# A change to a kernel

A Trainium2 kernel in raw Bass. Each change is traced through the code before it is run; then its result is given, and at the end why.

## The inputs

From the reference program:

~~~python
D_MODEL = 2048
BATCH = 1
SEQ = 256
DEPTH = 1
DEC_BATCH = 8
DEC_SEQ = 8
PAST_LEN = 2048
PAGE_SIZE = 128
N_META = 16
MIX_WIDTH = D_MODEL
GLA_WIDTH = MIX_WIDTH // 2
GLA_HEADS = 4
GLA_DV = GLA_WIDTH // GLA_HEADS
GLA_DK = GLA_DV // 2
GLA_KEY_WIDTH = GLA_HEADS * GLA_DK
GLA_RANK = 16
GLA_GATE_NORM = 16.0
GLA_CHUNK = 64
S5_WIDTH = MIX_WIDTH - GLA_WIDTH
S5_GROUP = 16
S5_GROUPS = S5_WIDTH // S5_GROUP
S5_STATE = 64
N_GROUPS = 4
EXPERTS_PER_GROUP = 8
N_EXPERTS = N_GROUPS * EXPERTS_PER_GROUP
EXPERT_HIDDEN = D_MODEL // 4
TOP_K = 2
EXPERT_BLOCK = 128
EPS = 1e-6
IN_COLS = 2 * GLA_KEY_WIDTH + 2 * GLA_WIDTH + GLA_RANK + S5_WIDTH
kernel_name = 'hymba_gla_s5_hmoe_step'
~~~

The reference program's inputs, by name, type and shape:

~~~text
x_prompt: float32 [1, 256, 2048]
x_sample: float32 [8, 8, 2048]
state_gla: float32 [1, 8, 4, 128, 256]
state_s5_re: float32 [1, 8, 64, 64]
state_s5_im: float32 [1, 8, 64, 64]
meta: float32 [16, 2048]
g_mix: float32 [1, 2048]
w_in: float32 [1, 2048, 4112]
w_gk2: float32 [1, 16, 512]
b_gk: float32 [1, 512]
g_gla: float32 [1, 4, 256]
lam_re: float32 [1, 64, 64]
lam_im: float32 [1, 64, 64]
log_dt: float32 [1, 64]
s5_b_re: float32 [1, 64, 64, 16]
s5_b_im: float32 [1, 64, 64, 16]
s5_c_re: float32 [1, 64, 16, 64]
s5_c_im: float32 [1, 64, 16, 64]
d_skip: float32 [1, 64, 16]
w_glu: float32 [1, 1024, 1024]
b_glu: float32 [1, 1024]
w_out: float32 [1, 2048, 2048]
g_ffn: float32 [1, 2048]
w_rg: float32 [1, 2048, 4]
b_rg: float32 [1, 4]
w_re: float32 [1, 4, 2048, 8]
b_re: float32 [1, 4, 8]
w_gate: float32 [1, 32, 2048, 512]
w_up: float32 [1, 32, 2048, 512]
w_down: float32 [1, 32, 512, 2048]
g_final: float32 [2048]
~~~

## The kernel

This version passes the check below. Parts that the changes do not touch are left out, as marked.

~~~python
import math
from contextlib import ExitStack
import concourse.bass as bass
from concourse import mybir
F32 = mybir.dt.float32
I32 = mybir.dt.int32
U32 = mybir.dt.uint32
BF16 = mybir.dt.bfloat16
ALU = mybir.AluOpType
ACT = mybir.ActivationFunctionType
AX = mybir.AxisListType
D = 2048
KT = D // 128
N_META, SEQ, NSEQ, DSEQ = 16, 256, 8, 8
NPRE = N_META + SEQ
NS = NSEQ * DSEQ
T = NPRE + NS
TO = SEQ + NS
XT_ROWS = T // 3
H, DK, DV = 4, 128, 256
RANK = 16
G, P, GC = 64, 64, 16
NJ = G * P // 128
CL = 32
NCP = (NPRE + CL - 1) // CL
PADT = NCP * CL - NPRE
NCS = NS // CL
NCH = NCP + NCS
SPC = CL // DSEQ
NG, EPG, NE, HID = 4, 8, 32, 512
CAP = 32
EPR = 4
SLOTS = EPR * CAP
NA = 2 * TO
NOVF = (NA - 1) // (CAP + 1)
NROUND = NE // EPR
GPAD = 8
NL = GPAD + NE
NOP = (NOVF + EPR - 1) // EPR
EPS = 1e-6
OFF_Q, OFF_K, OFF_V, OFF_R, OFF_A, OFF_U = 0, 512, 1024, 2048, 3072, 3088
MAGIC = 1.5 * 2.0 ** 23
# ... lines 43 to 45 left out
BIG = 3.0e38
NO_ROW = 4096
ARENA = 53188
TILES = ([("u", c) for c in range(8)] + [("a", 0)] + [("q", h) for h in range(4)] + [("k", h) for h in range(4)]
         + [("v", m) for m in range(8)] + [("r", m) for m in range(3)] + [("gk", h) for h in range(4)]
         + [("r", m) for m in range(3, 8)] + [("glu", c) for c in range(8)])
TIDX = {t: i for i, t in enumerate(TILES)}
CHUNKS = ([("u", i) for i in range(4)] + [("q", i) for i in range(2)] + [("k", i) for i in range(2)]
          + [("v", i) for i in range(4)] + [("r", i) for i in range(4)] + [("glu", i) for i in range(4)]
          + [("out", i) for i in range(8)])
CIDX = {c: i for i, c in enumerate(CHUNKS)}
COL0 = {"u": OFF_U, "q": OFF_Q, "k": OFF_K, "v": OFF_V, "r": OFF_R}
GLA_FRONT = [2 * TIDX[("r", 5)] + c for c in range(6)] + [2 * TIDX[("glu", c)] for c in range(5)]
GLA_BACK = [f + 1 for f in GLA_FRONT]
PAD_B_TILE, PAD_C_TILE = 3, 6
def s5_half_steps():
    return [2 * PAD_C_TILE - 1 + (j * 20) // 16 for j in range(NJ)]
class Steps:
    def __init__(self, eng, sem):
        self.eng, self.sem, self.n = eng, sem, 0
    def __call__(self, ins):
        ins.then_inc(self.sem, 1)
        self.n += 1
    def sync(self):
        if self.n:
            self.eng.wait_ge(self.sem, self.n)
class Region:
    def __init__(self, arena, start, size):
        self.arena, self.at, self.end = arena, start, start + size
    def take(self, *shape, parts=128):
        n = int(math.prod(shape))
        a = self.arena[0:parts, self.at:self.at + n]
        self.at += n
        assert self.at <= self.end, (self.at, self.end)
        if len(shape) == 1:
            return a
        names = "abcd"[:len(shape)]
        return a.rearrange(f"p ({' '.join(names)}) -> p {' '.join(names)}", **dict(zip(names[1:], shape[1:])))
def bc(ap, axis, n):
    shape = list(ap.shape)
    assert shape[axis] == 1
    shape[axis] = n
    return ap.broadcast_to(shape)
def build(nc, A):
    ctx = ExitStack()
    with ctx:
        def sem(name):
            return ctx.enter_context(nc.semaphore(name))
        arena = ctx.enter_context(nc.sbuf_tensor("arena", [128, ARENA], F32))
        ps = ctx.enter_context(nc.psum_tensor("ps", [128, 8, 512], F32))
        SIZE_A, SIZE_B, SIZE_C, SIZE_D = 24576, 8192, 5120, 12288
# ... lines 97 to 101 left out
        E = ra.take(2, 2, 4 * T)
        E = [E[:, b].rearrange("p r (j t) -> p r j t", j=4) for b in range(2)]
# ... lines 104 to 153 left out
        HT = r.take(4, CAP)
# ... lines 155 to 181 left out
        S = r.take(H, DV)
        BT = r.take(2, 8, 128)
        CT = r.take(2, 8, 128)
# ... lines 185 to 198 left out
        r = Region(arena, at_x, ARENA - at_x)
        ident = r.take(128)
        cmaskP = r.take(128)
        hmask = r.take(H)
# ... lines 203 to 317 left out
        wout_done = sem("wout_done")
        h_added = sem("h_added")
# ... lines 320 to 370 left out
        HALF = s5_half_steps()
        LATE = [HALF[j + 3] if j + 3 < NJ else HALF[-1] + 2 * (j + 4 - NJ) for j in range(NJ)]
        bu_at = {h: [j for j in range(NJ) if HALF[j] == h] for h in range(2 * len(TILES))}
        y_at = {h: [j for j in range(NJ) if LATE[j] == h] for h in range(2 * len(TILES))}
        TB = ((2, 3, 5, 6), (4, 7, 4, 7))
        YB = (4, 7)
        XB = (2, 3, 5, 6)
        OB = ((0, 1, 4), (5, 6, 7))
        FB = (5, 7)
        TR = [128, 128, 64]
        BU = [(2, 3), (5, 6)]
        (LR, LI, LDT, DT, X, TH, N_, R_, T1, T2, CARG, MAG, SI, CO, ABR, ABI, DEN, RDEN, FR, FI) = range(20)
        def pr(i):
            return prm[:, i, :]
        def st_count(c):
            return 2 * min(c, NCP) + 2 * SPC * max(c - NCP, 0)
        def h_last(ap):
            return ap[:, :, NPRE - 1:T:DSEQ]
        hn_rows = nc.dram_tensor("hn_rows", (TO, D), F32, kind="Internal").ap()
        def gate_up(i):
            return ps[:, 1, 256 * (i % 2):256 * (i % 2) + 256].rearrange("p (k x t) -> p k x t", k=4, x=2)
        block = ctx.enter_context(nc.Block())
        def chunk_view(ap):
            return ap.rearrange("p h i -> p (h i)")
# ... lines 395 to 496 left out
        def _(pool):
            gp = nc.gpsimd
            st = Steps(pool, pool_steps)
            def keep(ap, pattern, base, mult, count=masks_made):
                st.sync()
                return gp.affine_select(out=ap, in_=ap, compare_op=ALU.is_ge, fill=0.0, base=base,
                                        pattern=pattern, channel_multiplier=mult)
            st(gp.memset(ident, 1.0))
            st(keep(ident, [[-1, 128]], 0, 1))
            st.sync()
            keep(ident, [[1, 128]], 0, -1).then_inc(ident_made, 1)
            for m, w in ((cmaskP, CL), (cmaskS, DSEQ)):
                st(gp.memset(m, 1.0))
# ... lines 510 to 542 left out
            def mul(o, a, b):
                st(gp.tensor_tensor(o, a, b, ALU.mult))
            def add(o, a, b):
                st(gp.tensor_tensor(o, a, b, ALU.add))
            def sub(o, a, b):
                st(gp.tensor_tensor(o, a, b, ALU.subtract))
# ... lines 549 to 622 left out
            def cmul(o, a, e, w):
                t = [x[:, 0:NJ * w].rearrange("p (j w) -> p j w", w=w) for x in tw]
                er, ei = (bc(x.unsqueeze(2), 2, w) for x in e)
                st.sync()
                mul(t[0], a[0], er)
                mul(t[1], a[1], ei)
                mul(t[2], a[0], ei)
                mul(t[3], a[1], er)
                st.sync()
                sub(o[0], t[0], t[1])
                add(o[1], t[2], t[3])
            def cols(tab, a, b):
                return tab[:, 0, :, a:b], tab[:, 1, :, a:b]
# ... lines 636 to 715 left out
            for x in range(2):
                st(gp.tensor_tensor(fold2[:, x], ident[:, 2 * CAP * x:2 * CAP * x + CAP],
                                    ident[:, 2 * CAP * x + CAP:2 * CAP * x + 2 * CAP], ALU.add))
            st(gp.tensor_copy(slotL.rearrange("p (x s) -> p x s", x=4), bc(sloti[:, SLOTS - CAP:SLOTS].unsqueeze(1), 1, 4)))
            st(gp.tensor_scalar(slotq, slotp, float(SLOTS * (NROUND - 1)), None, ALU.add))
# ... lines 721 to 765 left out
        def _(act):
# ... lines 767 to 774 left out
            def load_table(func):
                st.sync()
                st(sc.activation(warm, ident[0:1, 0:1], func))
            load_table(ACT.Sqrt)
            def square(t):
                act.wait_ge(x_loaded[t], (32, 16, 32)[t])
                ejunk = arena[0:XT_ROWS, D * t:D * t + D]
                sc.activation(ejunk, xr[:, t, :], ACT.Square, accum_out=xss[0:XT_ROWS, 0, t:t + 1]).then_inc(xn_sq, 1)
            def root(t):
                act.wait_ge(xn_mean, t + 1)
                sc.activation(xss[0:XT_ROWS, 0, t:t + 1], xss[0:XT_ROWS, 0, t:t + 1], ACT.Sqrt).then_inc(xn_sqrt, 1)
# ... lines 786 to 806 left out
            def turn_copies(k):
                dst = (BT, CT)[k]
                for i in range(4):
                    act.wait_ge(pad_turned, 4 * k + i + 1)
                    out = dst[:, i // 2, 4 * (i % 2):4 * (i % 2) + 4, :].rearrange("p c x -> p (c x)")
                    sc.activation(out, ps[:, TB[k][i], :], ACT.Copy).then_inc((bt_ready, ct_ready)[k], 1)
            def decay(j):
                if j == 0:
                    act.wait_ge(trig_ready, 3)
                    act.wait_ge(masks_made, 1)
                if j >= 2:
                    act.wait_ge(scanned, 2 * (j - 1))
                sc.activation(dec[j % 2], s5mask, ACT.Copy, scale=prm[:, MAG, j:j + 1]).then_inc(dec_ready, 1)
            def keep_last(j):
                act.wait_ge(rotated, 2 * (j + 1))
                sc.activation(hl[:, :, :, j], h_last(Q1[j % 2]), ACT.Copy).then_inc(hl_saved, 1)
# ... lines 823 to 869 left out
            def copy_v(c):
                act.wait_ge(front_done, c + 1)
                if c >= 2:
                    act.wait_ge(st_done, st_count(c - 1))
                sc.activation(Vn[c % 2], ps[:, 4, 0:DV], ACT.Copy).then_inc(v_copied, 1)
            def read_o(c):
                if c >= 1:
                    act.wait_ge(o_done, c)
                    st(sc.activation(junk, ps[:, 6, 0:DV], ACT.Square, accum_out=gss[:, c - 1:c]))
                    sc.activation(o_all[:, c - 1, :], ps[:, 6, 0:DV], ACT.Copy).then_inc(o_read, 1)
            def scale_o(chunks):
                for c in chunks:
                    sc.activation(o_all[:, c, :], o_all[:, c, :], ACT.Copy, scale=gss[:, 16 + c:17 + c]).then_inc(o_scaled, 1)
# ... lines 883 to 955 left out
            def x_parts(m):
                for i in (0, 2):
                    act.wait_ge(x_turned, 4 * m + i + 1)
                    sc.activation(xT[:, 4 * i:4 * i + 4].rearrange("p k t -> p (k t)"), ps[:, 2, :], ACT.Copy)\
                        .then_inc(xT_a, 1)
# ... lines 961 to 979 left out
            def token_root(t):
                act.wait_ge(last_added, 2 * (t + 1))
                sc.activation(hn[0:TR[t], t, :], hrow[0:TR[t], t, :], ACT.Square, accum_out=ssum[0:TR[t], 8 + t:9 + t])\
                  .then_inc(fin_rstd[t], 1)
                act.wait_ge(fin_ss[t], 1)
                sc.activation(ssum[0:TR[t], 8 + t:9 + t], ssum[0:TR[t], 8 + t:9 + t], ACT.Sqrt).then_inc(fin_rstd[t], 1)
# ... lines 986 to 994 left out
            sc.activation(hsel, ps[:, 6, :], ACT.Copy).then_inc(hsel_copied, 1)
            expert(m_last, 3, None, True)
            load_table(ACT.Sqrt)
            act.wait_ge(yq_ready, 1)
# ... lines 999 to 1003 left out
        def _(dve):
            ve = nc.vector
            st = Steps(dve, dve_steps)
            def root_inverse(t):
                v = xss[0:XT_ROWS, 0, t:t + 1]
                dve.wait_ge(xn_sq, t + 1)
                ve.tensor_scalar(v, v, 1.0 / D, EPS, ALU.mult, ALU.add).then_inc(xn_mean, 1)
                dve.wait_ge(xn_sqrt, t + 1)
                ve.reciprocal(xss[0:XT_ROWS, 1, t:t + 1], v).then_inc(xn_rstd, 1)
            def scale(t):
                dve.wait_ge(xn_rstd, t + 1)
                ve.tensor_scalar(xr[:, t, :], xr[:, t, :], xss[0:XT_ROWS, 1, t:t + 1], None, ALU.mult).then_inc(xn_scaled[t], 1)
# ... lines 1016 to 1090 left out
            def read_y(c):
                dve.wait_ge(h_used, 4 * (c + 1))
                dve.wait_ge(vec_ready, 1)
                ve.scalar_tensor_tensor(out=zT[:, c, :], in0=uT[:, c, N_META:T], scalar=dsk[:, c:c + 1],
                                        in1=ps[:, YB[c % 2], 0:TO], op0=ALU.mult, op1=ALU.add).then_inc(y_read, 1)
# ... lines 1096 to 1105 left out
            def flat(x):
                return x.rearrange("p c h i -> p (c h i)")
# ... lines 1108 to 1179 left out
            def gate_s5(c):
                dve.wait_ge(proj_read, TIDX[("glu", c)] + 1)
                dve.wait_ge(z_ready, 1)
                ve.tensor_tensor(mixT[:, 8 + c, :], glu_t[c % 2], zT[:, c, :], ALU.mult).then_inc(mix_s5, 1)
# ... lines 1184 to 1336 left out
            def to_diagonals():
                for t in range(3):
                    for k in range(4):
                        src = (destf, ewt)[k // 2][0:TR[t], t, k % 2:k % 2 + 1]
                        ve.tensor_scalar(diag[0:TR[t], t, k, 0:TR[t]], ident[0:TR[t], 0:TR[t]], src, None, ALU.mult)\
                            .then_inc(diag_ready, 1)
            def spread_copies():
                for i, dst in enumerate((slotB, ewtB)):
                    dve.wait_ge(spread_done, i + 1)
                    ve.tensor_copy(dst, ps[:, 4 + 2 * i:6 + 2 * i, 0:TO]).then_inc(spread_copied, 1)
# ... lines 1347 to 1362 left out
            def add_part(m, i, last=False):
                t, j = i // 2, i % 2
                b_ = 2 if last and j else 4
                dve.wait_ge(sc_done, 6 * m + i + 1)
                d_ = hrow[0:TR[t], t, 1024 * j:1024 * j + 1024]
                ve.tensor_tensor(d_, d_, ps[0:TR[t], b_:b_ + 2, :].rearrange("p b c -> p (b c)"), ALU.add)\
                    .then_inc(last_added if last else sc_added, 1)
# ... lines 1370 to 1405 left out
            def x_parts(m):
                for i in (1, 3):
                    dve.wait_ge(x_turned, 4 * m + i + 1)
                    ve.tensor_copy(xT[:, 4 * i:4 * i + 4].rearrange("p k t -> p (k t)"), ps[:, 3, :]).then_inc(xT_b, 1)
            def select(m):
                dve.wait_ge(p_ready, 3 * m)
                ve.tensor_scalar(slot, slot, float(SLOTS), None, ALU.add).then_inc(p_step, 1)
                dve.wait_ge(p_step, m)
                for t in range(3):
                    ve.tensor_scalar(Psel[:, t], slot, destf[:, t, 0:1], None, ALU.is_equal).then_inc(p_half, 1)
                dve.wait_ge(p_half, 3 * m + 3)
                for t in range(3):
                    ve.scalar_tensor_tensor(out=Psel[:, t], in0=slot, scalar=destf[:, t, 1:2], in1=Psel[:, t],
                                            op0=ALU.is_equal, op1=ALU.add).then_inc(p_ready, 1)
# ... lines 1420 to 1443 left out
            def last_norm(t):
                rr = slice(0, TR[t])
                x_ = ssum[rr, 8 + t:9 + t]
                dve.wait_ge(fin_rstd[t], 1)
                ve.tensor_scalar(x_, x_, 1.0 / D, EPS, ALU.mult, ALU.add).then_inc(fin_ss[t], 1)
                dve.wait_ge(fin_rstd[t], 2)
                ve.reciprocal(ssum[rr, 12 + t:13 + t], x_).then_inc(fin_ss[t], 1)
                dve.wait_ge(fin_ss[t], 2)
                ve.scalar_tensor_tensor(out=hn[rr, t, :], in0=hrow[rr, t, :], scalar=ssum[rr, 12 + t:13 + t],
                                        in1=gfin[rr], op0=ALU.mult, op1=ALU.mult).then_inc(fin_ready, 1)
# ... lines 1454 to 1467 left out
            n = EPR * m_last + (EPR - 1)
            add_part(m_last, 0, True)
            add_part(m_last, 1, True)
            add_part(m_last, 2, True)
            last_norm(0)
            add_part(m_last, 3, True)
            add_part(m_last, 4, True)
            last_norm(1)
            add_part(m_last, 5, True)
            dve.wait_ge(rows_named, NROUND + 1)
            ve.tensor_copy(wq, ps[:, 1, 1:2]).then_inc(wq_ready, 1)
# ... lines 1479 to 1495 left out
            dve.wait_ge(wq_ready, 1)
            dve.wait_ge(weights_used, 12 * (n + 1))
            ve.scalar_tensor_tensor(out=yq, in0=ps[:, 7, :], scalar=wq, in1=hsel, op0=ALU.mult, op1=ALU.add)\
                .then_inc(yq_ready, 1)
            dve.wait_ge(yq_folded, 1)
            ve.tensor_scalar(ssq[:, 1:2], ps[:, 1, 2:3], 1.0 / D, EPS, ALU.mult, ALU.add).then_inc(yq_root, 1)
            dve.wait_ge(yq_root, 2)
            ve.reciprocal(ssq[:, 2:3], ssq[:, 1:2]).then_inc(yq_root, 1)
            dve.wait_ge(yq_root, 3)
            dve.wait_ge(yq_ss, 1)
            dve.wait_ge(gfinX_loaded, 64)
            ve.scalar_tensor_tensor(out=yq, in0=yq, scalar=ssq[:, 2:3], in1=gfinX, op0=ALU.mult, op1=ALU.mult)\
                .then_inc(yq_final, 1)
        @block.tensor
        def _(pe):
            te = nc.tensor
            pe.wait_ge(ident_made, 1)
            pe.wait_ge(lam_loaded, 32)
            for r_ in range(2):
                te.transpose(ps[:, 4, NJ * r_:NJ * r_ + NJ], lam_ld[:, r_, :], ident[0:NJ, 0:NJ])
            pe.wait_ge(ldt_spread, 1)
            te.transpose(ps[:, 4, 2 * NJ:3 * NJ], ldt_x.rearrange("j g p -> j (g p)"), ident[0:NJ, 0:NJ])
            pe.wait_ge(vec_loaded, 64)
            te.transpose(ps[:, 4, 3 * NJ:3 * NJ + 28], vec_ld, ident[0:28, 0:28]).then_inc(prm_turned, 1)
            for n in range(12):
                t, g = n // 4, n % 4
                pe.wait_ge(xn_scaled[t], 1)
                if n >= 4:
                    pe.wait_ge(xn_ready, n - 3)
                for k in range(4):
                    mm = te.transpose(ps[:, XB[n % 4], XT_ROWS * k:XT_ROWS * k + XT_ROWS],
                                      xr[:, t, 4 * g + k:D:KT], ident[0:XT_ROWS, 0:XT_ROWS])
                mm.then_inc(xn_turned, 1)
                if n == 11:
                    pe.wait_ge(s5_loaded, 16 * 6)
                    for m in range(4):
                        mm = te.transpose(ps[:, 7, 128 * m:128 * m + 128], st_ld[:, m, :], ident)
                    mm.then_inc(prm_turned, 1)
            pe.wait_ge(xn_ready, 12)
            def turn_pad(k):
                pe.wait_ge(pad_ready, k + 1)
                if k == 1:
                    pe.wait_ge(bt_ready, 4)
                for i in range(4):
                    if k == 1 and i >= 2:
                        pe.wait_ge(ct_ready, i - 1)
                    for x in range(4):
                        mm = te.transpose(ps[:, TB[k][i], 128 * x:128 * x + 128], pad[:, i // 2, 4 * (i % 2) + x, :], ident)
                    mm.then_inc(pad_turned, 1)
            def s5_in(j):
                c, q = j // 4, j % 4
                rows = slice(32 * q, 32 * q + 32)
                pe.wait_ge(proj_read, c + 1)
                if j == 0:
                    pe.wait_ge(bt_ready, 4)
                if j >= 2:
                    pe.wait_ge(bu_read, j - 1)
                for r_ in range(2):
                    te.matmul(ps[:, BU[j % 2][r_], 0:T], BT[rows, r_, c, :], uT[rows, c, :], start=True, stop=True)\
                      .then_inc(bu_done, 1)
            def s5_out(j):
                c, q = j // 4, j % 4
                cols_ = slice(32 * q, 32 * q + 32)
                pe.wait_ge(rotated, 2 * (j + 1))
                if j == 0:
                    pe.wait_ge(ct_ready, 4)
                if q == 0 and c >= 2:
                    pe.wait_ge(y_read, c - 1)
                for r_ in range(2):
                    mm = te.matmul(ps[cols_, YB[c % 2], 0:TO], CT[:, r_, c, cols_], Q1[j % 2][:, r_, N_META:T],
                                   start=(r_ == 0), stop=(r_ == 1))
                mm.then_inc(h_used, 1)
            def gla_front(c):
                f = FB[c % 2]
                if c == 0:
                    pe.wait_ge(gates_ready, 3)
                    pe.wait_ge(y_read, 8)
                    pe.wait_ge(masks_made, 2)
                if c >= 1:
                    pe.wait_ge(v_copied, c)
                if c >= 2:
                    pe.wait_ge(front_ready, 2 * (c - 1))
                for hf in range(2):
                    te.transpose(ps[:, 4, 128 * hf:128 * hf + 128], vT[:, hf, c, :], ident)
                te.transpose(ps[:, f, 256:384], chunk_view(kT[:, c]), ident)
                te.matmul(ps[:, f, 384:512], chunk_view(en[:, c]), chunk_view(qT[:, c]), start=True, stop=True)\
                  .then_inc(front_done, 1)
            def gla_back(c):
                sample = c >= NCP
                pe.wait_ge(v_copied, c + 1)
                pe.wait_ge(front_ready, 2 * (c + 1))
                if c >= 2:
                    pe.wait_ge(o_read, c - 1)
                if c >= 1:
                    pe.wait_ge(st_added, 2 * st_count(c))
                if sample:
                    pe.wait_ge(ss_loaded[c - NCP], 16 * SPC)
                if c:
                    te.matmul(ps[:, 6, 0:DV], PTm[c % 2], Vn[c % 2], start=True, stop=False, skip_group_check=True)
                    for s_ in range(SPC if sample else 1):
                        for h_ in range(H):
                            rows = slice(CL * h_, CL * h_ + CL)
                            lhs = qexp[:, h_, s_, :] if sample else qT[:, c, h_, :]
                            rhs = sstate[c - NCP][:, s_, h_] if sample else S[:, h_]
                            last = s_ == (SPC if sample else 1) - 1
                            mm = te.matmul(ps[rows, 6, 0:DV], lhs, rhs, start=False, stop=last, skip_group_check=True)
                    mm.then_inc(o_done, 1)
                n = 2 * SPC if sample else 2
                for i in range(n):
                    if i >= 2:
                        pe.wait_ge(st_added, 2 * (st_count(c) + i - 1))
                    for x in range(2):
                        if sample:
                            m = (2 * (i % 2) + x) * SPC + i // 2
                        else:
                            m = 2 * i + x
                        mm = te.matmul(ps[:, 2 + i % 2, 256 * x:256 * x + 256], Kexp[:, m, :], Vn[c % 2],
                                       start=True, stop=True)
                    mm.then_inc(st_done, 1)
            def gla_half(h_):
                for c in range(NCH):
                    if GLA_BACK[c] == h_:
                        gla_back(c)
                    if GLA_FRONT[c] == h_:
                        gla_front(c)
            for p, (kind, i) in enumerate(TILES):
                if p == PAD_B_TILE:
                    turn_pad(0)
                if p == PAD_C_TILE:
                    turn_pad(1)
                gla_half(2 * p)
                if p >= 2:
                    pe.wait_ge(proj_read, p - 1)
                n = CIDX[(kind, i // 2)] if kind in ("u", "q", "k", "v", "r", "glu") else None
                if n is not None and i % 2 == 0:
                    pe.wait_ge(ring_loaded[n % 2], 16 * (n // 2 + 1))
                if kind == "glu" and i == 0:
                    pe.wait_ge(z_ready, 1)
                if kind in ("a", "gk"):
                    pe.wait_ge(small_loaded, 2 * 16)
                kt = 8 if kind == "glu" else 1 if kind == "gk" else KT
                if kind == "gk":
                    pe.wait_ge(proj_read, TIDX[("a", 0)] + 1)
                for k in range(kt):
                    if k == (kt // 2 if kt > 1 else 0):
                        for j in bu_at[2 * p + 1]:
                            s5_in(j)
                        for j in y_at[2 * p + 1]:
                            s5_out(j)
                        gla_half(2 * p + 1)
                    if k == 0:
                        for j in bu_at[2 * p]:
                            s5_in(j)
                        for j in y_at[2 * p]:
                            s5_out(j)
                    out = ps[:, p % 2, 0:T]
                    if kind == "a":
                        mm = te.matmul(ps[0:RANK, p % 2, 0:T], wa[:, k, :], xnT[:, k, :], start=(k == 0), stop=(k == kt - 1))
                    elif kind == "gk":
                        mm = te.matmul(out, wgk[:, DK * i:DK * i + DK], aT, start=True, stop=True)
                    else:
                        w = ring[n % 2][:, 0:256 * kt].rearrange("p (k n) -> p k n", n=256)[:, k, 128 * (i % 2):128 * (i % 2) + 128]
                        x = zT[:, k, :] if kind == "glu" else xnT[:, k, N_META:T] if kind == "r" else xnT[:, k, :]
                        o = out if kind not in ("r", "glu") else out[:, 0:TO]
                        mm = te.matmul(o, w, x, start=(k == 0), stop=(k == kt - 1))
                mm.then_inc(proj_done, 1)
            pe.wait_ge(hl_saved, NJ)
            pe.wait_ge(st_added, 2 * st_count(NCH))
            for r_ in range(2):
                te.transpose(ps[0:NJ, 2 + r_, 0:128], hl[:, r_, 0, :], ident)
                for m in range(2):
                    mm = te.transpose(ps[:, 2 + r_, 128 + 128 * m:256 + 128 * m],
                                      hl[:, r_, 1 + 4 * m:5 + 4 * m, :].rearrange("p s j -> p (s j)"), ident)
                mm.then_inc(hl_turned, 1)
            pe.wait_ge(hl_copied, 2)
            for c in range(NCH - 1):
                pe.wait_ge(o_scaled, c + 1)
                for hf in range(2):
                    n = 2 * c + hf
                    if n >= 4:
                        pe.wait_ge(mix_gla, n - 3)
                    te.transpose(ps[:, XB[n % 4], 0:128], o_all[:, c, 128 * hf:128 * hf + 128], ident).then_inc(o_turned, 1)
            pe.wait_ge(mix_s5, 8)
            pe.wait_ge(mix_gla, 2 * (NCH - 1))
            for i in range(8):
                n = CIDX[("out", i)]
                pe.wait_ge(ring_loaded[n % 2], 16 * (n // 2 + 1))
                w = ring[n % 2].rearrange("p (k n) -> p k n", n=256)
                for t in range(3):
                    if i >= 2:
                        pe.wait_ge(h_added, 3 * (i - 2) + t + 1)
                    for m in range(16):
                        if t < 2:
                            mm = te.matmul(ps[:, OB[i % 2][t], 0:256], mixT[:, m, 128 * t:128 * t + 128], w[:, m, :],
                                           start=(m == 0), stop=(m == 15))
                        else:
                            for x in range(2):
                                mm = te.matmul(ps[NS * x:NS * x + NS, OB[i % 2][t], 0:128], mixT[:, m, SEQ:TO],
                                               w[:, m, 128 * x:128 * x + 128], start=(m == 0), stop=(m == 15))
                    mm.then_inc(wout_done, 1)
            pe.wait_ge(h_added, 24)
            for n in range(12):
                t, g_ = n // 4, n % 4
                pe.wait_ge(hn_ready, t + 1)
                if n >= 4:
                    pe.wait_ge(hnT_ready, n - 3)
                for k in range(4):
                    mm = te.transpose(ps[:, XB[n % 4], TR[t] * k:TR[t] * k + TR[t]], hn[0:TR[t], t, 4 * g_ + k:D:KT],
                                      ident[0:TR[t], 0:TR[t]])
                mm.then_inc(hn_turned, 1)
            pe.wait_ge(hnT_ready, 12)
            for k in range(KT):
                mm = te.matmul(ps[64 * (k % 2):64 * (k % 2) + NL, 7, 0:TO], Wr[:, k, :], hnT[:, k, :],
                               start=(k < 2), stop=(k >= KT - 2))
            mm.then_inc(logits_done, 1)
            pe.wait_ge(logitsT_ready, 2)
            for t in range(3):
                mm = te.transpose(ps[0:TR[t], 4, NL * t:NL * t + NL], logT[:, 0, 128 * t:128 * t + TR[t]], ident[0:NL, 0:NL])
            mm.then_inc(logits_turned, 1)
            pe.wait_ge(m_ready, 1)
            for t in range(4):
                for t2 in range(min(t + 1, 3)):
                    mm = te.matmul(ps[:, 4, NE * t:NE * t + NE], (tri16 if t2 == t else ones16)[0:TR[t2]], M01[0:TR[t2], t2, :],
                                   start=(t2 == 0), stop=(t2 == min(t, 2)))
            mm.then_inc(rank_done, 1)
            def gather(m, quarters=range(4), sel=0):
                pe.wait_ge(p_ready, 3 * (sel + 1))
                for i in quarters:
                    if i == 2:
                        pe.wait_ge(xT_a, 2 * m + 1)
                    if i == 3:
                        pe.wait_ge(xT_b, 2 * m + 1)
                    for k in range(4):
                        for t in range(3):
                            mm = te.matmul(ps[:, 2 + i % 2, SLOTS * k:SLOTS * (k + 1)], hn[:, t, 4 * i + k:D:KT],
                                           Psel[:, t, :], start=(t == 0), stop=(t == 2))
                    mm.then_inc(x_turned, 1)
            def name_first_rows():
                pe.wait_ge(p_ready, 3)
                for t in range(3):
                    te.matmul(ps[:, 3, 0:1], Psel[0:TR[t], t, :], tokf[0:TR[t], t:t + 1], start=(t == 0), stop=False)
                pe.wait_ge(p_half, 3)
                for t in range(3):
                    mm = te.matmul(ps[:, 3, 0:1], Psel2[0:TR[t], t, :], tokf[0:TR[t], t:t + 1], start=False, stop=(t == 2))
                mm.then_inc(rows_named, 1)
            def name_rows(m):
                pe.wait_ge(p_ready, 3 * (m + 1))
                for t in range(3):
                    mm = te.matmul(ps[:, 3, 0:1], Psel[0:TR[t], t, :], tokf[0:TR[t], t:t + 1], start=(t == 0), stop=(t == 2))
                mm.then_inc(rows_named, 1)
            def turn_rows(m, loads=None, quarters=range(4)):
                first = isinstance(m, int) and m == 0
                pe.wait_ge(rows_loaded, 16 * (m + 1) if loads is None else 16 * (loads + 1))
                for i in quarters:
                    if i == 2:
                        pe.wait_ge(xT_a, 2 * m + 1)
                    if i == 3:
                        pe.wait_ge(xT_b, 2 * m + 1)
                    for k in range(4):
                        mm = te.transpose(ps[:, 2 + i % 2, SLOTS * k:SLOTS * (k + 1)], (xrow0 if first else xrow)[:, 4 * i + k:D:KT], ident)
                    mm.then_inc(x_turned, 1)
            def spread():
                pe.wait_ge(diag_ready, 12)
                for k in range(4):
                    for t in range(3):
                        mm = te.matmul(ps[:, 4 + k, 128 * t:128 * t + TR[t]], ones[0:TR[t], :],
                                       diag[0:TR[t], t, k, 0:TR[t]], start=True, stop=True)
                    if k % 2:
                        mm.then_inc(spread_done, 1)
            def add_back(m, i, last=False):
                t, j = i // 2, i % 2
                b_ = 2 if last and i % 2 else 4
                rows = slice(0, SLOTS - CAP if last else SLOTS)
                if i == 0:
                    if last:
                        pe.wait_ge(sc_added, 6 * m)
                    done = EPR - 1 if last else EPR
                    pe.wait_ge(out_a, 2 * EPR * m + 2 * done)
                    pe.wait_ge(out_b, 2 * EPR * m + 2 * done)
                    pe.wait_ge(wsel_ready, m + 1)
                elif not last:
                    pe.wait_ge(sc_added, 6 * m + i)
                elif i >= 2:
                    pe.wait_ge(last_added, i - 1)
                for x in range(2):
                    mm = te.matmul(ps[0:TR[t], b_ + x, :], Wsel[rows, 128 * t:128 * t + TR[t]],
                                   Os[rows, 1024 * j + 512 * x:1024 * j + 512 * x + 512], start=True, stop=True)
                mm.then_inc(sc_done, 1)
            def take_rows(m):
                pe.wait_ge(p_ready, 3 * (m + 3))
                for t in range(3):
                    te.matmul(ps[:, 1, 0:1], Psel[0:TR[t], t, :], tokf[0:TR[t], t:t + 1], start=(t == 0), stop=(t == 2))
                pe.wait_ge(wrow_ready, 1)
                pe.wait_ge(rconst, 2)
                te.matmul(ps[:, 1, 1:2], fold[SLOTS - CAP:SLOTS, :], wrow[SLOTS - CAP:SLOTS], start=True, stop=True)\
                  .then_inc(rows_named, 1)
                pe.wait_ge(last_added, 6)
                for t in range(3):
                    for x in range(4):
                        mm = te.matmul(ps[CAP * x:CAP * x + CAP, 6, :], Psel[0:TR[t], t, CAP * x:CAP * x + CAP],
                                       hrow[0:TR[t], t, 512 * x:512 * x + 512], start=(t == 0), stop=(t == 2))
                mm.then_inc(hsel_done, 1)
            def expert(m, i, inputs, ahead=None, rows_of=None):
                n, first = EPR * m + i, isinstance(m, int) and m == 0
                back = i == 0 and not first
                start = first and not i
                last = rows_of is not None and i == EPR - 1
                if start:
                    name_first_rows()
                    turn_rows(0, None, range(2))
                else:
                    if rows_of is not None and i == 0:
                        turn_rows(m, rows_of)
                    elif i == 0 and inputs is not None:
                        gather(inputs, range(4), inputs + 1)
                    pe.wait_ge(xT_a, 2 * m + 2)
                    pe.wait_ge(xT_b, 2 * m + 2)
                if last:
                    for x in range(4):
                        add_back(m, x, True)
                for q in range(4):
                    if start:
                        pe.wait_ge((xT_a, xT_b)[q % 2], q // 2 + 1)
                    if last and q == 3:
                        take_rows(m)
                    if q % 2 == 0:
                        pe.wait_ge(piece_loaded[2 * q], 16 * (n + 1))
                        pe.wait_ge(piece_loaded[2 * q + 2], 16 * (n + 1))
                    elif last:
                        pe.wait_ge(piece_loaded[2 * q - 1], 16)
                        pe.wait_ge(piece_loaded[2 * q + 1], 16)
                    for k in range(2):
                        for x in range(4):
                            up, at = x // 2, 2 * k + x % 2
                            mm = te.matmul(ps[CAP * x:CAP * x + CAP, 0, :], xT[:, 4 * q + at, CAP * i:CAP * i + CAP],
                                           wpiece[4 * (q // 2) + 2 * up + q % 2][:, HID * at:HID * at + HID],
                                           start=(q == 0 and k == 0), stop=(q == 3 and k == 1))
                        if k == 1:
                            mm.then_inc(weights_used, 2)
                        if back and q in (1, 2):
                            add_back(m - 1, 2 * (q - 1) + k)
                        if last and q < 2 and k == 1:
                            add_back(m, 4 + q, True)
                    if start and q < 2:
                        turn_rows(0, None, range(2 + q, 3 + q))
                if start:
                    spread()
                elif back:
                    add_back(m - 1, 4)
                elif i and inputs is not None:
                    turn_rows(inputs)
                if ahead is not None:
                    name_rows(ahead)
                pe.wait_ge(gu_copied, n + 1)
                if start:
                    pe.wait_ge(rconst, 2)
                for k in range(4):
                    at = 256 * (i % 2) + 2 * CAP * k
                    mm = te.matmul(ps[:, 1, at:at + 2 * CAP], GUs[:, k:HID:4], fold2.rearrange("p x t -> p (x t)"),
                                   start=True, stop=True)
                mm.then_inc(gu_turned, 1)
                if back:
                    add_back(m - 1, 5)
                pe.wait_ge(hid_ready, n + 1)
                if start:
                    pe.wait_ge(spread_copied, 2)
                elif not first or i >= 2:
                    pe.wait_ge(out_a, 2 * (n - 1))
                    pe.wait_ge(out_b, 2 * (n - 1))
                for k in range(4):
                    if k % 2 == 0:
                        pe.wait_ge(piece_loaded[8 + k], 16 * (n + 1))
                    elif last:
                        pe.wait_ge(piece_loaded[8 + k], 16)
                    for x in range(4):
                        mm = te.matmul(ps[CAP * x:CAP * x + CAP, 6 + i % 2, :], HT[:, k, :],
                                       wpiece[8 + k][:, 512 * x:512 * x + 512],
                                       start=(k == 0), stop=(k == 3))
                    mm.then_inc(weights_used, 1)
            expert(0, 0, 0, 1)
            expert(0, 1, None)
            expert(0, 2, None)
            expert(0, 3, 1)
            with pe.Fori(1, NROUND - 2) as m:
                expert(m, 0, None, m + 1)
                expert(m, 1, None)
                expert(m, 2, None)
                expert(m, 3, m + 1)
            expert(NROUND - 2, 0, None, NROUND - 1)
            for i in range(1, EPR):
                expert(NROUND - 2, i, None)
            pe.wait_ge(small_done, 1)
            n_over = pe.value_load(novf[0:1, 0:1], min_val=0, max_val=NOP)
            with pe.Fori(0, NOP) as o:
                with pe.If(n_over > o):
                    expert(o + (NROUND - 1), 0, o + (NROUND - 1))
                    for i in range(1, EPR):
                        expert(o + (NROUND - 1), i, None)
                pe.nop()
            for i in range(EPR):
                expert(n_over + (NROUND - 1), i, None, None, NROUND - 1)
            pe.wait_ge(yq_ss, 1)
            te.matmul(ps[:, 1, 2:3], fold, ssq[:, 0:1], start=True, stop=True).then_inc(yq_folded, 1)
_INS = ["x_prompt", "x_sample", "state_gla", "state_s5_re", "state_s5_im", "meta", "g_mix", "w_in", "w_gk2", "b_gk",
        "g_gla", "lam_re", "lam_im", "log_dt", "s5_b_re", "s5_b_im", "s5_c_re", "s5_c_im", "d_skip", "w_glu", "b_glu",
        "w_out", "g_ffn", "w_rg", "b_rg", "w_re", "b_re", "w_gate", "w_up", "w_down", "g_final"]
_OUTS = {"y_prompt": (1, 256, 2048), "y_sample": (8, 8, 2048), "new_gla_prompt": (1, 1, 4, 128, 256),
         "new_s5_re_prompt": (1, 1, 64, 64), "new_s5_im_prompt": (1, 1, 64, 64), "new_gla_sample": (1, 8, 4, 128, 256),
         "new_s5_re_sample": (1, 8, 64, 64), "new_s5_im_sample": (1, 8, 64, 64)}
def kernel(**inputs):
    import numpy as _np
    import concourse.bacc as _bacc
    from concourse import mybir as _mybir
    from concourse.bass_utils import run_bass_kernel_spmd as _run
    nc = _bacc.Bacc("TRN2", target_bir_lowering=False, num_devices=1)
    arrays, args = {}, {}
    for name in _INS:
        a = _np.ascontiguousarray(inputs[name])
        arrays[f"in_{name}"] = a
        args[name] = nc.dram_tensor(f"in_{name}", a.shape, _mybir.dt.from_np(a.dtype), kind="ExternalInput").ap()
    for name, shape in _OUTS.items():
        args[name] = nc.dram_tensor(f"out_{name}", shape, _mybir.dt.float32, kind="ExternalOutput").ap()
    build(nc, args)
    r = _run(nc, [arrays], core_ids=[0])
    return tuple(r.results[0][f"out_{name}"] for name in _OUTS)
~~~

## The check

Each version is built for the chip and then run in the instruction-level simulator with its race detector on. The run must end, and the outputs must be finite and agree with the reference within bounds. A version can fail by a data race, a semaphore race, a deadlock, NaN or inf, wrong values, a read of memory that it has not written, or a refusal by the build. The simulator fills memory that was never written with NaN and refuses most reads of bytes that still belong to an earlier tile.

## Change 1, to the kernel above

~~~diff
--- before.py
+++ after.py
@@ -1693,6 +1693,10 @@
                                 mm = te.matmul(ps[NS * x:NS * x + NS, OB[i % 2][t], 0:128], mixT[:, m, SEQ:TO],
                                                w[:, m, 128 * x:128 * x + 128], start=(m == 0), stop=(m == 15))
                     mm.then_inc(wout_done, 1)
+            def keep_warm(n):
+                for _ in range(n):
+                    te.matmul(ps[:, 0, 0:128], ident, ident, start=True, stop=True)
+            keep_warm(20)
             pe.wait_ge(h_added, 24)
             for n in range(12):
                 t, g_ = n // 4, n % 4
@@ -1802,6 +1806,7 @@
                 last = rows_of is not None and i == EPR - 1
                 if start:
                     name_first_rows()
+                    keep_warm(20)
                     turn_rows(0, None, range(2))
                 else:
                     if rows_of is not None and i == 0:
~~~

### Trace

1. Hunks in order.
   - Hunk 1 defines `keep_warm(n)`: n matmuls `te.matmul(ps[:, 0, 0:128], ident, ident, start=True, stop=True)`, with no semaphore increment and no wait. `keep_warm(20)` is called after the out-projection loop and before `pe.wait_ge(h_added, 24)`. It touches PSUM bank 0, all 128 partitions, columns 0 to 127, and reads `ident`.
   - Hunk 2 calls `keep_warm(20)` in `expert` when `start` holds, between `name_first_rows()` and `turn_rows(0, None, range(2))`. It touches the same bank and operand.

2. Operand legality. `ident = r.take(128)` is fp32 [128, 128] in SBUF, so K=128, M=128, N=128. The output is 512 bytes per partition inside one 2 KiB bank. TensorE writes fp32 to PSUM, which is legal. The PE program opens with `pe.wait_ge(ident_made, 1)`, and ident's last write, `keep(ident, [[1, 128]], 0, -1).then_inc(ident_made, 1)`, precedes that. The operand is written and ordered.

3. Who holds bank 0 when hunk 1 runs? `OB = ((0, 1, 4), (5, 6, 7))`, and the loop writes `ps[:, OB[i % 2][t], 0:256]` for t < 2.
   - i=0: banks 0, 1, 4; i=1: banks 5, 6, 7, with no `h_added` wait on either.
   - i=2, t=0: bank 0 again, guarded by `pe.wait_ge(h_added, 3 * (i - 2) + t + 1)` = 1.
   - i=6, t=0: bank 0, columns 0 to 255, guarded by `h_added` >= 13. This is the 19th `wout_done`.
   - i=7: banks 5, 6, 7, guarded by `h_added` >= 16, 17, 18.

   The last tile placed in bank 0 is therefore i=6, t=0, overlapping the warming columns 0 to 127.

4. Is the consumer of that tile finished before the warming matmuls? The loop's numbering gives one `h_added` per tile: tile (i, t) is number 3i+t+1, so (6, 0) is released by `h_added` >= 19. The total of 8 x 3 = 24 agrees with `pe.wait_ge(h_added, 24)`. The highest value PE has waited for at the call is 18, from i=7, t=2. Counts 19 to 24 remain outstanding, and the wait for 24 stands after the call. The adder's body is left out, but the printed guards state the release protocol for these banks.

5. Could another wait imply 19? For i=7, `pe.wait_ge(ring_loaded[n % 2], 16 * (n // 2 + 1))` concerns a weight chunk in the ring slot last used by out chunk 5, which depends on that chunk's matmuls, not on the reading of tile (6, 0). The loading lines are left out, yet a load of chunk 7 needs nothing from tile (6, 0). `mix_s5` and `mix_gla` precede the loop. No printed wait supplies the order.

6. Consequence. PE finishes i=7's matmuls and issues twenty writes to bank 0 while the other engine's read of tile (6, 0) is ordered only after `wout_done` 19. Read and overwrite are unordered. The time spent on i=7 may let the read finish first in practice, but no semaphore says so. The Trainium skill's PSUM page states that TensorE writing while another engine reads the same bank and quadrant raises a collision and asks for semaphores by bank. If the overwrite lands first, identity values also enter the residual sum.

7. Second call. By then `h_added` >= 24 has passed, so all out tiles are read. Between, PE uses banks 2, 3, 5, 6 for hn transposes, 7 for logits, 4 for ranks, and 3 for `name_first_rows`. Bank 0 is free among the printed lines. Does the open accumulation suffer? The group in bank 3 is closed by its `stop`, and bank 0 is a different zero region.

8. After it, `expert(0, 0, ...)` writes `ps[CAP * x:CAP * x + CAP, 0, :]` with `start=(q == 0 and k == 0)`, clearing each 32-partition quadrant's bits and overwriting all 512 columns. Matmuls complete in program order, so the identity values vanish. The reader of bank 0 follows the expert's counts, and `keep_warm` increments none. This place holds.

9. Deadlock check: no wait or increment was added or removed, so every count stays as it was.

10. Weighing: the second call is harmless. The first writes bank 0 before the release of tile (6, 0), on every schedule unordered. Wrong values are only possible with particular timing, while the race detector should see the missing order regardless. The expected first failure is a data race on PSUM bank 0.

Verdict before the run: it fails with a data race (chance of passing: 4 in 100).

### Result

The version failed with a data race.

~~~text
PsumBankConflict: PSUM bank conflict (core 0): PE WRITE(ps) and the earlier DVE READ(ps) both use PSUM bank 0, partitions 0-31, and nothing orders them: the earlier instruction is DVE instruction #615 and engine PE is only synchronized with DVE instructions through #614.
Prior Instruction I-3004 : DVE TensorTensor wait:S[wout_done]>=19 out=[dt.float32@arena_set+39424:[[53188, 128], [1, 256]]] in=[dt.float32@arena_set+39424:[[53188, 128], [1, 256]], dt.float32@ps_set:[[4096, 128], [1, 256]]] op=AluOpType.add  update:S[h_added]++1
Current Instruction I-5630 :  PE Matmult out=[dt.float32@ps_set:[[4096, 128], [1, 128]]] in=[dt.float32@arena_set+50176:[[53188, 128], [1, 128]], dt.float32@arena_set+50176:[[53188, 128], [1, 128]]] start_tensor_calc=True stop_tensor_calc=True tile_size=(128, 128) tile_position=(0, 0) 
~~~

## Trying a fix

Step 4 found it: DVE #615 is the add that waits for `wout_done` >= 19 and reads tile (6, 0), while PE is synchronized only through #614, `h_added` 18. The first `keep_warm(20)` must wait for 19; the remaining five adds read other banks.

~~~diff
--- before.py
+++ after.py
@@ -1697,4 +1697,5 @@
                 for _ in range(n):
                     te.matmul(ps[:, 0, 0:128], ident, ident, start=True, stop=True)
+            pe.wait_ge(h_added, 19)
             keep_warm(20)
             pe.wait_ge(h_added, 24)
~~~

The wait for 19 covers the last DVE read of bank 0; adds 20 to 24 read banks 1, 4, 5, 6 and 7. Their increments follow the nineteenth on the same engine, so the count stays ordered. That add needs only `wout_done` 19, already issued, so no deadlock arises. The second call follows the wait for 24, and the expert restarts bank 0. A left-out user of bank 0 is the small remaining risk. Chance of passing: 95 in 100.

The patched version passed the check.

The pass confirms that the wait for `h_added` 19 orders the twenty writes after the last out-projection read of bank 0; the patched version was not run on a chip. The patch cures the fault and adds no more order than bank 0 needs. Both warming calls stay, and the first may still overlap adds 20 to 24. It gives up only a start of the warming matmuls before add 19 is done. No other printed place needs the mend.

## Why change 1 failed

The rule comes from the message and the Trainium skill's PSUM page: two engines on one bank and quadrant need a semaphore; where their accesses meet in time, the chip raises an error and data may be wrong. Before the change, `pe.wait_ge(h_added, 24)` stood ahead of every later matmul.

A chip is exposed to the fault. Whether the accesses would overlap is not run: 32 matmuls of i=7, t=2 precede the warming writes, so the read would likely finish first.

The trace in hindsight. The trace's forecast was right, and steps 3 and 4 decided it; both hold. Step 4 leaned on printed guards for the adder, whose body is left out; the message shows it as a DVE add updating `h_added`. Step 5 judged `ring_loaded` partly on left-out loading lines, and the message agrees that no such order exists. Step 8's reader of bank 0 also rests on left-out lines; the patched version keeps the second call, and the simulator reports no conflict there.

To carry over. When filler matmuls are added to a PSUM bank, find the bank's last tile, number its reader's increment, and check that a wait already passed on PE at that point reaches that number, or implies it through another semaphore; a later wait protects nothing before it.
